# A change to a kernel

A Trainium2 kernel in raw Bass. Each change is traced through the code before it is run; then its result is given, and at the end why.

## The inputs

From the reference program:

~~~python
D_MODEL = 1024
BATCH = 1
SEQ = 512
DEPTH = 1
N_META = 16
GRID_W = 64
NA_WIN_ROWS = 8
NA_WIN_COLS = 16
NA_HEADS = 8
NA_HEAD_DIM = 64
NA_WIDTH = NA_HEADS * NA_HEAD_DIM
GLA_HEADS = 4
GLA_DK = 64
GLA_DV = 128
GLA_KW = GLA_HEADS * GLA_DK
GLA_VW = GLA_HEADS * GLA_DV
GLA_GATE_RANK = 16
GLA_GATE_TAU = 16.0
GLA_CHUNK = 64
MIX_WIDTH = NA_WIDTH + GLA_VW
IN_COLS = 3 * NA_WIDTH + 2 * GLA_KW + 2 * GLA_VW + 2 * GLA_GATE_RANK
D_FF = 2816
CONV_W = 3
RMS_EPS = 1e-6
N_HEADS = 8
HEAD_DIM = 64
ATTN_WIDTH = N_HEADS * HEAD_DIM
IDX_HEADS = 8
IDX_DIM = 64
TOPK_MAX = 256
Q_BLOCK = 128
CONV_CH = 512
CONV_WIDTH = 31
D_FF_2 = -(-8 * D_MODEL // (3 * 256)) * 256
N_MOD = 6
EPS = 1e-6
_drawn_inputs = setup_inputs
def setup_inputs(seed=0):
    out = dict(first_inputs(seed))
    for name, value in second_inputs(seed + 1).items():
        if name != "x":
            out[name + "_2"] = value
    return out
def setup_inputs(seed=0):
    import zlib
    import numpy as np
    out = dict(_drawn_inputs(seed))
    spreads = {}
    factors = {'ffn_conv_b': 3.201,
     'norm_mix_g_2': 8.0,
     'b_dw_2': 23.913,
     'conv_ln_g_2': 37.753,
     'conv_ln_b_2': 39.032,
     'norm_ffn_g_2': 8.0,
     'b_ada_2': 4.335,
     'norm_final_g_2': 7.697}
    for name, (base, spread) in spreads.items():
        noise = np.random.default_rng([zlib.crc32(name.encode()), seed]).standard_normal(out[name].shape)
        drawn = base * np.exp(spread * noise) if base else spread * noise
        out[name] = __import__('jax').numpy.asarray(drawn.astype(out[name].dtype))
    for name, factor in factors.items():
        out[name] = (out[name] * factor).astype(out[name].dtype)
    return out
~~~

## The kernel

This version passes the check below. Parts that the changes do not touch are left out, as marked.

~~~python
import numpy as np
import concourse.bass as bass
from concourse import mybir
from contextlib import ExitStack
F32 = mybir.dt.float32
F32R = mybir.dt.float32r
I32 = mybir.dt.int32
ALU = mybir.AluOpType
ACT = mybir.ActivationFunctionType
AX = mybir.AxisListType
P = 128
D = 1024
KD = D // P
SEQ = 512
META = 16
T = META + SEQ
EPS = 1e-6
GRID_W, GRID_R = 64, 8
NA_H, DH = 8, 64
GLA_H, DK, DV, CHUNK = 4, 64, 128, 64
NCHUNK = SEQ // CHUNK + 1
RANK = 16
ZW = 2 * RANK
DFF = 2816
JF = DFF // P
CONVF = 3
CONV_CH, CONV_W = 512, 31
NMOD = 6
UROW = 576
FT0 = 12
FT = T - FT0
TOPK = 128
TAKEN = -3e38
RING = 4
BLK = 8
ADA_RING = 5
ADA_EARLY = 40
VECS = [("mix_pre", 8), ("na_gain", 4), ("gate_bias", 4), ("gla_gain", 1), ("mix_post", 8),
        ("ffn_pre", 8), ("cw", 44 * CONVF), ("cb", 44), ("ffn_post", 8),
        ("mix2", 8), ("w_dw", 4 * CONV_W), ("b_dw", 4), ("ln_g", 4), ("ln_b", 4), ("ffn2", 8),
        ("b_ada", 48), ("final", 8), ("c", 8), ("eps", 1)]
VCOL = {}
_at = 0
for _n, _w in VECS:
    VCOL[_n] = _at
    _at += _w
NVEC = _at
UNITS = [("z", 1), ("q_gl", 2), ("k_gl", 2), ("v_gl", 4), ("mixed", 16), ("w_o", 8), ("ffn_in", 2 * JF), ("ffn_out", 24),
         ("u2", 8), ("qi2", 4), ("ki2", 1), ("q2", 4), ("k2", 4), ("v2", 4),
         ("ga2", 8), ("gb2", 8), ("proj2", 8), ("out2", 8), ("ffn_in2", 2 * JF), ("ffn_out2", 24)]
U0 = {}
_at = 0
for _n, _w in UNITS:
    U0[_n] = _at
    _at += _w
NUNIT = _at
T0 = {}
_at = 0
for _n, _w in UNITS:
    T0[_n] = _at
    _at += {"ffn_out": 8, "ffn_out2": 0, "proj2": 16, "out2": 0}.get(_n, _w)
# ... lines 62 to 68 stand in the diff
def na_places(a):
    c0, W = na_window(a)
    body, meta = (META, 0) if a < 2 else (0, 8 * W)
    bias = (0, 272, 288, 688)[a]
    return c0, W, body, meta, bias
def na_window(a):
    lo, hi = max(0, 16 * (a - 1)), min(GRID_W, 16 * (a + 2))
    return lo, hi - lo
def chunk_place(c):
    if c == 0:
        return 4, 0, META, 0
    return (c - 1) // 2, CHUNK * ((c - 1) % 2), CHUNK, META + CHUNK * (c - 1)
def conv_order():
    order = [(0, k) for k in range(14)]
    for j in range(3):
        first = [(j, k) for k in range(14, CONV_W)]
        second = [(j + 1, k) for k in range(14)]
        for i, op in enumerate(first):
            order.append(op)
            if i < len(second):
                order.append(second[i])
    return order + [(3, k) for k in range(14, CONV_W)]
def ada_by(j):
    return min(ADA_EARLY, ADA_RING + 5 * j // 3)
def gate_pieces(st):
    share = [4, 5] * 4 + [2, 2, 2, 2, 2, 2, 2, 2] + [3, 3, 2]
    first = 4 + sum(share[:st])
    return list(range(first, first + share[st]))
def build(nc, wstream, ada, hT, vecs, consts, masks, scanm, bias, up, out):
    ctx = ExitStack()
    with ctx:
        def sb(name, shape, at, dt=F32):
            return nc.alloc_sbuf_tensor_at(name, shape, dt, offset=at)
        class Signals(dict):
            def __missing__(self, name):
                self[name] = ctx.enter_context(nc.semaphore(name))
                return self[name]
        s = Signals()
        at = 16512
        h = sb("h", [P, KD, T], at); at += KD * T * 4
        U_AT = at
        uhi = sb("uhi", [P, KD, UROW], at, F32R)[:, :, 0:T]; at += KD * UROW * 4
        ulo = sb("ulo", [P, KD, UROW], at, F32R)[:, :, 0:T]; at += KD * UROW * 4
        xhi = sb("xhi", [P, KD, SEQ], U_AT + 512, F32R)
        xlo = sb("xlo", [P, KD, SEQ], U_AT + 512 + KD * SEQ * 4, F32R)
        raw = sb("raw", [P, RING, BLK * P], at)
        wlo = sb("wlo", [P, RING, BLK * P], at, F32R); at += RING * BLK * P * 4
        whi = sb("whi", [P, RING, BLK * P], at, F32R); at += RING * BLK * P * 4
        vec = sb("vec", [P, NVEC], at); at += -(-4 * NVEC // 64) * 64
        ident = sb("ident", [P, P], at); at += 512
        ones = sb("ones", [P, P], at); at += 512
        small = sb("small", [P, 160], at); at += 640
        A0 = -(-at // 64) * 64
        def arena(offset):
            return A0 + offset
        def v(name, k=0, n=1):
            return vec[:, VCOL[name] + k:VCOL[name] + k + n]
        csilu = small[:, 0:8]
        mod = small[:, 8:56]
        gm2 = small[:, 56:64]
        gf2 = small[:, 64:72]
# ... lines 130 to 347 left out
        def _(pe):
# ... lines 349 to 498 left out
            def piece(x):
                i, r = x // 4, x % 4
                n, t = U0["mixed"] + i, T0["mixed"] + i
                if r == 0:
                    unit_ready(n)
                    pe.wait_ge(s["evac_done"], t if i else t - 1)
                ins = product(G[:, 0], n % RING, [(k, k) for k in (2 * r, 2 * r + 1)], uhi, ulo, 0, T,
                              first=(r == 0), last=(r == 3), halves=None if MIXED[i][0] == "g" else ROWS4)
                if r == 3:
                    ins.then_inc(s["unit_used"], 1)
# ... lines 509 to 513 left out
            for x in range(4):
                piece(x)
# ... lines 516 to 518 left out
            for i in range(5):
# ... lines 520 to 522 left out
                if i < 4:
                    piece(4 + i)
            pe.wait_ge(s["kend_done"], 4)
            for i in range(5):
# ... lines 527 to 530 left out
                piece(8 + i)
            for i in range(NCHUNK - 1):
# ... lines 533 to 545 left out
                piece(13 + i)
# ... lines 547 to 579 left out
            piece(21)
            for i in range(5):
# ... lines 582 to 584 left out
                piece(22 + i)
            piece(27)
# ... lines 587 to 611 left out
                    pe.wait_ge(s["na_s"], st)
                else:
                    pe.wait_ge(s["gln_done"], 4)
                first = 8 * c0 + (META if a >= 2 else 0)
                for par in range(2):
                    last = pe.matmul(B4[:, par, 0:8 * W + META], qna[par * DH:(par + 1) * DH, hp, META + P * a:META + P * (a + 1)],
                                     kna[par * DH:(par + 1) * DH, hp, first:first + 8 * W + META], start=True, stop=True)
                last.then_inc(s["na_s_ps"], 1)
            def na_transposes(st):
                c0, W, body, meta, _bias = na_places(st % 4)
                nb = W // 16
                turned_free(st)
                pe.wait_ge(s["vna_done"], 1 + sum(st >= x for x in (5, 9, 13)))
                if st >= 12:
                    pe.wait_ge(s["meta_s_read"], 1)
                if st >= 13:
                    pe.wait_ge(s["meta_pt"], 1)
                for par in range(2):
                    pe.wait_ge(s["na_p"], 2 * st + par + 1)
                    for b in range(nb):
                        pe.transpose(B4[:, 2 + par, b * P:(b + 1) * P],
                                     sc[:, st % 3, par, body + b * P:body + (b + 1) * P], ident[:, :])
                    pe.transpose(B4[0:META, 2 + par, nb * P:(nb + 1) * P], sc[:, st % 3, par, meta:meta + META], ident[:, :])\
                        .then_inc(s["na_t_ps"], 1)
            def na_values(st):
                hp, a = st // 4, st % 4
                c0, W = na_window(a)
                nb = W // 16
                if a == 0 and hp >= 1:
                    pe.wait_ge(s["na_rb"], hp)
                if a == 0 and hp >= 2:
                    pe.wait_ge(s["na_div"], hp - 1)
                if st == 0:
                    pe.wait_ge(s["gln_done"], 3)
                pe.wait_ge(s["vna_done"], hp + 1)
                pe.wait_ge(s["na_pt0"], st + 1)
                pe.wait_ge(s["na_pt1"], st + 1)
                for b in range(nb + 1):
                    n, tile = (P, c0 // 16 + b) if b < nb else (META, 4)
                    for par in range(2):
                        hh = 2 * hp + par
                        last = pe.matmul(G[par * DH:(par + 1) * DH, 1, hp % 2, a * P:(a + 1) * P],
                                         vna[0:n, tile, hh * DH:(hh + 1) * DH], pt[0:n, st % 2, par, b * P:(b + 1) * P],
                                         start=(b == 0), stop=(b == nb))
                last.then_inc(s["na_o_ps"], 1)
            def na_factors(hp):
                pe.wait_ge(s["na_rinv"], hp + 1)
                if hp >= 1:
                    pe.wait_ge(s["na_div"], hp)
                for a in range(4):
                    last = pe.transpose(G[:, 1, (hp + 1) % 2, a * P:(a + 1) * P],
                                        rbn[:, 2 * a:2 * a + 2, :].rearrange("p a d -> p (a d)"), ident[:, :])
                last.then_inc(s["na_r_ps"], 1)
            def meta_turn():
                pe.wait_ge(s["na_o_scaled"], 1)
                for f in range(4):
                    last = pe.transpose(G[:, 0, 1, f * META:(f + 1) * META], metok[:, f * P:(f + 1) * P], ident[0:META, 0:META])
                last.then_inc(s["na_turned"], 1)
            pe.wait_ge(s["gln_done"], 2)
            values_by_token(0)
            for st in range(18):
# ... lines 673 to 687 stand in the diff
                if st in (5, 9, 13):
                    turned_free(st)
                    values_by_token((st - 1) // 4)
                if st == 12:
                    turned_free(st)
                    for par in range(2):
                        for hp in range(4):
                            last = pe.matmul(B4[0:META, 2 + par, hp * META:(hp + 1) * META],
                                             qna[par * DH:(par + 1) * DH, hp, 0:META],
                                             kna[par * DH:(par + 1) * DH, hp, 0:META], start=True, stop=True)
                    last.then_inc(s["meta_s_ps"], 1)
                if st == 13:
                    pe.wait_ge(s["meta_e"], 1)
                    for hh in range(NA_H):
                        last = pe.transpose(B4[0:META, 3, P + hh * META:P + (hh + 1) * META],
                                            msc[:, hh * META:(hh + 1) * META], ident[0:META, 0:META])
                    last.then_inc(s["meta_t_ps"], 1)
                if st == 14:
                    pe.wait_ge(s["meta_pt"], 1)
                    pe.wait_ge(s["evac_done"], T0["w_o"])
                    for hh in range(NA_H):
                        i = 4 * (hh % 2) + hh // 2
                        last = pe.matmul(G[0:META, 0, 0, hh * DH:(hh + 1) * DH], mpt[:, i * META:(i + 1) * META],
                                         vna[0:META, 4, hh * DH:(hh + 1) * DH], start=True, stop=True)
                    last.then_inc(s["meta_o_ps"], 1)
                if st == 16:
                    meta_turn()
            W2 = U0["w_o"]
            def mixed_blocks(x, blocks, first, last):
                for i, k in enumerate(blocks):
                    split_ready("mix", k - 4 if k >= 4 else k + 4)
                    ins = product(G[:, 1 - x], (W2 + x) % RING, [(k, k)], uhi, ulo, FT0, FT,
                                  first=(first and i == 0), last=(last and i == len(blocks) - 1))
                return ins
            unit_ready(W2 + 1)
            pe.wait_ge(s["meta_kept"], 1)
            mixed_blocks(1, (4, 5, 6, 7), True, False)
            pe.wait_ge(s["na_s"], 16)
            pe.wait_ge(s["na_acc"], 3)
            for x in range(2):
                pe.matmul(B4[:, x, 0:T // 2], ones[:, :], accn[:, x * (T // 2):(x + 1) * (T // 2)], start=True, stop=False)
            pe.wait_ge(s["na_sq"], 4)
            pe.matmul(B4[:, 0, META:T // 2], ones[:, :], sqn[:, 1, META:T // 2], start=False, stop=True)
            pe.matmul(B4[:, 1, 0:T // 2], ones[:, :], sqn[:, 1, T // 2:T], start=False, stop=True).then_inc(s["na_ss"], 1)
            unit_ready(W2)
            pe.wait_ge(s["na_div"], 4)
            mixed_blocks(0, (4, 5, 6, 7), True, False)
            for k in range(4):
                for x in range(2):
                    last = mixed_blocks(x, (k,), False, k == 3)
                    if k == 3:
                        last.then_inc(s["unit_used"], 1)
            for i in range(2, 7):
                fm_tile(U0["w_o"] + i, T0["w_o"] + i, FT0, FT, order=GLA_FIRST)
            n, t, hw = U0["w_o"] + 7, T0["w_o"] + 7, FT // 2
            unit_ready(n)
            tile_free(t)
            product(G[:, t % 2, 0:1], n % RING, [(k, k) for k in GLA_FIRST], uhi, ulo, FT0, hw).then_inc(s["tile_half"], 1)
            product(G[:, t % 2, 1:2], n % RING, [(k, k) for k in GLA_FIRST[:4]], uhi, ulo, FT0 + hw, hw, last=False)
            sum_half("mix_post", 0)
            product(G[:, t % 2, 1:2], n % RING, [(k, k) for k in GLA_FIRST[4:]], uhi, ulo, FT0 + hw, hw, first=False)\
# ... lines 749 to 890 left out
                    pe.wait_ge(s["ln_added"], 6)
                    pe.matmul(G[:, 0, 1, :], ones[:, :], lnt[:, 0, :], start=True, stop=True).then_inc(s["ln_ps"], 1)
            def gate_piece(x):
                quarter(*(("ga2", x // 4) if x < 32 else ("gb2", x // 4 - 8)), x % 4)
            def scores2(r):
                b, m = r // 4, r % 4
                if r >= 1:
                    pe.wait_ge(s["s2_read"], 2 * r)
                else:
                    pe.wait_ge(s["idx_acc"], 24)
                    pe.wait_ge(s["evac_done"], T0["k2"] + 4)
                for par in range(2):
                    last = pe.matmul(B4[:, par, 0:P * (b + 1)], q2[par * 64:(par + 1) * 64, m, P * b:P * (b + 1)],
                                     k2[par * 64:(par + 1) * 64, m, 0:P * (b + 1)], start=True, stop=True)
                last.then_inc(s["s2_ps"], 1)
            def transposes2(r):
                b = r // 4
                for par in range(2):
                    pe.wait_ge(s["p2_done"], 2 * r + par + 1)
                    if r >= 1:
                        pe.wait_ge(s["pt2_done"], 2 * r + par - 1)
                    for c in range(b + 1):
                        last = pe.transpose(G[:, par, 1, c * P:(c + 1) * P], S2[:, 2 * (r % 2) + par, c * P:(c + 1) * P], ident[:, :])
                    last.then_inc(s["t2_ps"], 1)
            def values2(r):
                b, m = r // 4, r % 4
                pe.wait_ge(s["pt2_done"], 2 * r + 2)
                if m == 0 and b >= 1:
                    pe.wait_ge(s["rb_done"], b)
                if m == 0 and b >= 2:
                    pe.wait_ge(s["al_done"], b - 1)
                for c in range(b + 1):
                    for par in range(2):
                        hh = 2 * m + par
                        last = pe.matmul(B4[par * 64:(par + 1) * 64, 2 + b % 2, m * P:(m + 1) * P],
                                         v2[:, c, hh * 64:(hh + 1) * 64], pt2[r % 2][:, par, c * P:(c + 1) * P],
                                         start=(c == 0), stop=(c == b))
                last.then_inc(s["o2_ps"], 1)
            def factors2(b):
                pe.wait_ge(s["rinv2"], b + 1)
                if b >= 1:
                    pe.wait_ge(s["al_done"], b)
                for m in range(4):
                    last = pe.transpose(B4[:, 2 + (b + 1) % 2, m * P:(m + 1) * P],
                                        rbc[:, 2 * m:2 * m + 2, :].rearrange("p a d -> p (a d)"), ident[:, :])
                last.then_inc(s["r2_ps"], 1)
            for x in range(3):
                gate_piece(x)
            scores2(0)
            pe.wait_ge(s["lnc_done"], 4)
            pe.wait_ge(s["lnv_read"], 1)
            pe.wait_ge(s["evac_done"], T0["v2"] + 4)
            for i in range(4):
                if i >= 2:
                    pe.wait_ge(s["v2_done"], i - 1)
                for f in range(4):
                    last = pe.transpose(G[:, i % 2, 1, f * P:(f + 1) * P], v2T[:, f, i * P:(i + 1) * P], ident[:, :])
                last.then_inc(s["v2_ps"], 1)
            gate_piece(3)
            pe.wait_ge(s["v2_done"], 4)
            for st in range(19):
# ... lines 952 to 968 stand in the diff
                unit_ready(n)
                if i == 0:
                    pe.wait_ge(s["cl_done"], 4)
                if i == 1:
                    pe.wait_ge(s["pt2_done"], 32)
                    pe.wait_ge(s["al_done"], 4)
                for ct in range(2):
                    x = 2 * i + ct
                    pe.wait_ge(s["evac_done"], T0["proj2"] + (x - 1 if i == 0 else x - 3))
                    last = product(proj_bank(x).unsqueeze(1), n % RING, [(4 * ct + k, k) for k in range(4)], hi, lo, 0, SEQ)
                    last.then_inc(s["proj_first" if ct == 0 else "unit_used"], 1)
            pe.wait_ge(s["evac_done"], T0["out2"] - 2)
            two_tiles(U0["out2"], T0["out2"], lambda k: pe.wait_ge(s["ml_done"], k + 1), mh, ml, W=SEQ,
                      free=lambda t: None)
            for i in range(2, 8):
                n, t = U0["out2"] + i, T0["out2"] + i
                unit_ready(n)
                residual_free("out2", i)
                if i < 7:
                    product(G[:, t % 2], n % RING, [(k, k) for k in range(KD)], mh, ml, 0, SEQ).then_inc(s["unit_used"], 1)
                else:
                    product(G[:, t % 2, 0:1], n % RING, [(k, k) for k in range(KD)], mh, ml, 0, HW).then_inc(s["tile_half"], 1)
                    product(G[:, t % 2, 1:2], n % RING, [(k, k) for k in range(4)], mh, ml, HW, HW, last=False)
                    sum_half("ffn2", 0)
                    product(G[:, t % 2, 1:2], n % RING, [(k, k) for k in range(4, KD)], mh, ml, HW, HW, first=False)\
                        .then_inc(s["unit_used"], 1)
            sum_half("ffn2", 1)
            ffn_in("ffn_in2", "ffn2", SEQ)
            mod_turned(5, ada_sum, G[:, :, 1, :])
            ffn_out("ffn_out2", lambda t: residual_free("ffn_out2", t - T0["ffn_out2"]))
        @block.scalar
        def _(act):
            rounded = [0]
            def hi_through(n):
                while rounded[0] <= min(n, NUNIT - 1):
                    m = rounded[0]
                    act.wait_ge(s[f"unit_in{m % RING}"], 16 * (m // RING) + 16)
                    act.activation(whi[:, m % RING, :], raw[:, m % RING, :], ACT.Copy).then_inc(s["unit_hi"], 1)
                    rounded[0] += 1
            def ln_and_exp():
                nc.scalar.preload_act_table_set("natural_log_exp_and_others")
            def square(norm, k, src):
                r, W = NORMS[norm]
                depth = square_depth(norm)
                if k >= depth:
                    if norm in ADDED:
                        act.wait_ge(s["sq_added"], added_before(norm) + k + 1 - depth)
                    else:
                        act.wait_ge(s["sq_used"], KD * unadded(norm) + k - 1)
                act.activation(scratch(norm)[0][:, k % depth, 0:W], src, ACT.Square).then_inc(s["sq_done"], 1)
            def root(norm):
                r, W = NORMS[norm]
                nh, hw = norm_halves(W)
                rstd = scratch(norm)[2]
                if norm in ADDED:
                    act.wait_ge(s["ss_ps"], ADDED.index(norm) + 1)
                else:
                    act.wait_ge(s["sq_used"], KD * (unadded(norm) + 1))
                act.activation(rstd[:, 0:W].rearrange("p (x w) -> p x w", x=nh), B4[:, 0:nh, 0:hw], ACT.Ln,
                               bias=v("eps"), scale=1.0 / D).then_inc(s["ln_done"], 1)
# ... lines 1029 to 1138 left out
            def after_piece(x):
                if x % 4 == 3:
                    i = x // 4
                    hi_through(U0["mixed"] + i + RING - 1)
                    if i == 4:
                        act.wait_ge(s["evac_done"], T0["mixed"] + 4)
                        act.activation(csilu, v("c", 0, 8), ACT.Silu).then_inc(s["csilu"], 1)
                        act.activation(sg[:, :, :], sg[:, :, :], ACT.Silu).then_inc(s["sg_done"], 1)
                        ln_and_exp()
            for x in range(4):
                after_piece(x)
            for i in range(5):
                n = P if i < 4 else META
                act.wait_ge(s["vgl_ps"], i + 1)
                act.activation(vgl[0:n, i, :], B4[0:n, i % 4, :], ACT.Copy).then_inc(s["vgl_done"], 1)
                if i < 4:
                    after_piece(4 + i)
            act.wait_ge(s["vgl_ps"], 5)
            for i in range(5):
                n = P if i < 4 else META
                act.wait_ge(s["kend_ps"], i + 1)
                act.activation(kendT[0:n, i, :], B4[0:n, (i + 1) % 4, :], ACT.Copy).then_inc(s["kendT_done"], 1)
                after_piece(8 + i)
            for x in range(13, 22):
                after_piece(x)
            for i in range(5):
                n, t0 = (P, META + P * i) if i < 4 else (META, 0)
                act.wait_ge(s["ogl_ps"], i + 1)
                for par in range(2):
                    ins = act.activation(oT[:, par:4:2, t0:t0 + n],
                                         G[:, 1, par, 0:2 * P].rearrange("p (a n) -> p a n", a=2)[:, :, 0:n], ACT.Copy)
                ins.then_inc(s["ogl_done"], 1)
                after_piece(22 + i)
            act.wait_ge(s["ogl_done"], 5)
            for hh in range(GLA_H):
                act.activation(gsq[:, hh, :], oT[:, hh, :], ACT.Square).then_inc(s["gsq_done"], 1)
            after_piece(27)
            for hh in range(GLA_H):
                act.wait_ge(s["gss_ps"], hh + 1)
                bank = G[:, 1, :, 0:T // 2] if hh == 2 else B4[:, 2 * (hh % 3 % 2):2 * (hh % 3 % 2) + 2, 0:T // 2]
                act.activation(grs[:, hh, :].rearrange("p (x w) -> p x w", x=2), bank, ACT.Ln,
                               bias=v("eps"), scale=1.0 / DV).then_inc(s["gln_done"], 1)
            def vna_evac(hp):
                act.wait_ge(s["vna_ps"], hp + 1)
                act.activation(vna[:, 0:4, hp * P:(hp + 1) * P], B4[:, 2, :].rearrange("p (a n) -> p a n", a=4), ACT.Copy)
                act.activation(vna[0:META, 4, hp * P:(hp + 1) * P], B4[0:META, 3, 0:P], ACT.Copy).then_inc(s["vna_done"], 1)
            def na_exp(st):
                hp, a = st // 4, st % 4
                W = na_window(a)[1]
                act.wait_ge(s["na_nmx"], st + 1)
                if a == 0 and hp >= 2:
                    act.wait_ge(s["na_rinv"], hp - 1)
                for par in range(2):
                    act.activation(sc[:, st % 3, par, 0:8 * W + META], sc[:, st % 3, par, 0:8 * W + META], ACT.Exp,
                                   bias=nmx[:, 2 * (st % 3) + par:2 * (st % 3) + par + 1],
                                   accum_out=row_sum[:, hp % 2, 2 * a + par:2 * a + par + 1]).then_inc(s["na_p"], 1)
            def na_pt_evac(st):
                nb = na_window(st % 4)[1] // 16
                act.wait_ge(s["na_t_ps"], 2 * st + 1)
                if st >= 2:
                    act.wait_ge(s["na_o_ps"], st - 1)
                act.activation(pt[:, st % 2, 0, 0:(nb + 1) * P], B4[:, 2, 0:(nb + 1) * P], ACT.Copy).then_inc(s["na_pt0"], 1)
            def na_factor_kept(hp):
                act.wait_ge(s["na_r_ps"], hp + 1)
                if hp >= 1:
                    act.wait_ge(s["na_div"], hp)
                act.activation(rbs[:, :], G[:, 1, (hp + 1) % 2, :], ACT.Copy).then_inc(s["na_rb"], 1)
            def na_square(hp):
                act.wait_ge(s["na_div"], hp + 1)
                if hp >= 2:
                    act.wait_ge(s["na_acc"], 1)
                act.activation(sqn[:, hp % 2, META:T], otT[:, hp, META:T], ACT.Square).then_inc(s["na_sq"], 1)
            vna_evac(0)
# ... lines 1212 to 1223 stand in the diff
                    act.activation(grs[:, :, :], grs[:, :, :], ACT.Exp, scale=-0.5).then_inc(s["grs_done"], 1)
                if st in (3, 7):
# ... lines 1226 to 1232 stand in the diff
                    act.activation(msc[:, :], msc[:, :], ACT.Exp).then_inc(s["meta_e"], 1)
                    act.wait_ge(s["meta_t_ps"], 1)
                if st in (5, 9, 13):
                    vna_evac((st - 1) // 4)
                if st == 13:
                    act.activation(mpt[:, :], B4[0:META, 3, P:2 * P], ACT.Copy).then_inc(s["meta_pt"], 1)
                if st in (14, 15):
                    act.wait_ge(s["unit_used"], U0["w_o"])
                    for k in (0, 1) if st == 14 else (2, 3):
                        act.wait_ge(s["ogl_out"], k + 1)
                        act.activation(uhi[:, 4 + k, :], oT[:, k, :], ACT.Copy).then_inc(s["uhi_done"], 1)
                if st in (6, 10, 14):
                    na_square((st - 6) // 4)
                if st == 16:
                    act.wait_ge(s["na_turned"], 1)
                    act.activation(otT[:, :, 0:META], G[:, 0, 1, 0:4 * META].rearrange("p (f n) -> p f n", f=4), ACT.Copy)\
                        .then_inc(s["meta_kept"], 1)
                    act.wait_ge(s["meta_kept"], 1)
                    act.activation(sqm[:, :, :], otT[:, :, 0:META], ACT.Square).then_inc(s["meta_sq"], 1)
                if st in (5, 9, 13, 17):
                    na_factor_kept((st - 5) // 4)
            na_square(3)
            act.wait_ge(s["na_ss"], 1)
            act.activation(rstdn[:, :].rearrange("p (x w) -> p x w", x=2), B4[:, 0:2, 0:T // 2], ACT.Ln,
                           bias=v("eps"), scale=1.0 / 512).then_inc(s["na_ln"], 1)
            act.wait_ge(s["na_ln"], 1)
            act.activation(rstdn[:, :], rstdn[:, :], ACT.Exp, scale=-0.5).then_inc(s["na_rstd"], 1)
            for f in range(4):
                act.wait_ge(s["na_u"], f + 1)
                act.activation(uhi[:, f, :], sqn[:, f % 2, :], ACT.Copy).then_inc(s["uhi_done"], 1)
            ln_and_exp()
            for i in range(7):
                t = T0["w_o"] + i
                evac("w_o", i, m1[:, i, :], W=FT, ahead=0)
                act.wait_ge(s["evac_done"], t + 1)
                square("mix_post", i, m1[:, i, :])
                hi_through(U0["w_o"] + i + RING - 1)
            t = T0["w_o"] + 7
            for half in range(2):
                cols = slice(FT // 2 * half, FT // 2 * (half + 1))
                if half == 0:
                    act.wait_ge(s["tile_half"], HALVED.index("mix_post") + 1)
                else:
                    act.wait_ge(s["unit_used"], U0["w_o"] + 8)
                square_half("mix_post", half, G[:, t % 2, half, 0:FT // 2])
                act.activation(m1[:, 7, cols], G[:, t % 2, half, 0:FT // 2], ACT.Copy)\
                    .then_inc(s["half_step" if half == 0 else "evac_done"], 1)
                hi_through(U0["w_o"] + 7 + RING - 1)
                root_half("mix_post", half)
            for k in range(KD):
                act.wait_ge(s["h_done"], k + 1)
                square("ffn_pre", k, h[:, k, FT0:T])
                act.activation(uhi[:, k, 0:FT], h[:, k, FT0:T], ACT.Copy, scale=v("ffn_pre", k)).then_inc(s["uhi_done"], 1)
            root("ffn_pre")
            def ffn_act(p):
                x = p % 3
                for n in (U0["ffn_in"] + 2 * p, U0["ffn_in"] + 2 * p + 1):
                    tile_ready(n)
                    hi_through(n + RING - 1)
                act.wait_ge(s["conv_done"], 2 * p + 2)
# ... lines 1293 to 1499 left out
        def _(dve):
# ... lines 1501 to 1643 left out
            def after_piece(x):
                if x % 4 < 3:
                    return
                i = x // 4
                kind, m = MIXED[i]
                dve.wait_ge(s["unit_used"], U0["mixed"] + i + 1)
                if kind == "g":
                    normed(sg[:, m, :], G[:, 0])
                elif kind == "v":
                    if m >= 2:
                        dve.wait_ge(s["vna_ps"], m - 1)
                    evac_columns(i, vT[:, m % 2, :])
                else:
                    evac_columns(i, (qna if kind == "q" else kna)[:, m, :])
            for x in range(13):
                after_piece(x)
            dve.memset(S[:, 0, 0, :, :], 0.0)
            link(dve.memset(S[:, 1, NCHUNK - 1, :, :], 0.0))
            for i in range(NCHUNK - 1):
# ... lines 1663 to 1671 left out
                after_piece(13 + i)
            dve.wait_ge(s["gmask_in"], 16)
            link(dve.memset(Amat[:, :, :], 0.0))
            for i in range(5):
# ... lines 1676 to 1681 left out
                        if d == 1:
                            link(last)
                        last = dve.copy_predicated(
                            Amat[0:n, i % 2, 256 * par:256 * par + 256].rearrange("p (a c) -> p a c", a=2)[:, :, 0:n],
                            gmask[0:n, d, 0:n].unsqueeze(1).broadcast_to([n, 2, n]),
                            B4[0:n, 2 * (i % 2) + par, 256 * d:256 * d + 256].rearrange("p (a c) -> p a c", a=2)[:, :, 0:n])
                last.then_inc(s["amat_done"], 1)
                after_piece(21 + i)
            after_piece(26)
            after_piece(27)
            def gla_output(hh):
                dve.wait_ge(s["grs_done"], 1)
                dve.wait_ge(s["sg_done"], 1)
                link(dve.scalar_tensor_tensor(oT[:, hh, :], oT[:, hh, :], v("gla_gain"), grs[:, hh, :],
                                              ALU.mult, ALU.mult))
                dve.tensor_tensor(oT[:, hh, :], oT[:, hh, :], sg[:, hh, :], ALU.mult).then_inc(s["ogl_out"], 1)
            def na_soft(st):
                hp, a = st // 4, st % 4
                c0, W, body, meta, first = na_places(a)
                b = st % 3
                N = 8 * W + META
                if a == 0:
                    dve.wait_ge(s[f"bias_in{hp % 2}"], 16 * (hp // 2) + 16)
                dve.wait_ge(s["na_s_ps"], st + 1)
                if st >= 3:
                    dve.wait_ge(s["na_t_ps"], 2 * (st - 2))
                dve.scalar_tensor_tensor(sc[:, b, :, 0:N], B4[:, 0:2, 0:N], DH ** -0.5, biasn[:, hp % 2, :, first:first + N],
                                         ALU.mult, ALU.add).then_inc(s["na_s"], 1)
                dve.wait_ge(s["na_s"], st + 1)
                dve.tensor_reduce(nmx[:, 2 * b:2 * b + 2], sc[:, b, :, 0:N], AX.X, ALU.max, negate=True)\
                   .then_inc(s["na_nmx"], 1)
            def na_pt_copy(st):
                nb = na_window(st % 4)[1] // 16
                dve.wait_ge(s["na_t_ps"], 2 * st + 2)
                if st >= 2:
                    dve.wait_ge(s["na_o_ps"], st - 1)
                dve.tensor_copy(pt[:, st % 2, 1, 0:(nb + 1) * P], B4[:, 3, 0:(nb + 1) * P]).then_inc(s["na_pt1"], 1)
            def na_inverse(hp):
                dve.wait_ge(s["na_p"], 8 * (hp + 1))
                link(dve.reciprocal(rinv, row_sum[:, hp % 2, :]))
                if hp >= 1:
                    dve.wait_ge(s["na_r_ps"], hp)
                dve.tensor_copy(rbn[:, :, :], rinv.unsqueeze(2).broadcast_to([P, 8, DH])).then_inc(s["na_rinv"], 1)
            def na_divide(hp):
                dve.wait_ge(s["na_rb"], hp + 1)
                dve.wait_ge(s["na_o_ps"], 4 * (hp + 1))
                dve.tensor_tensor(otT[:, hp, META:T].rearrange("p (r c) -> p c r", r=GRID_R),
                                  G[:, 1, hp % 2, :].rearrange("p (c r) -> p c r", r=GRID_R),
                                  rbs[:, :].rearrange("p (c r) -> p c r", r=GRID_R), ALU.mult).then_inc(s["na_div"], 1)
            def na_add(hp):
                dve.wait_ge(s["na_sq"], hp + 1)
                a = accn[:, META:T]
                if hp >= 2:
                    dve.wait_ge(s["na_acc"], 1)
                dve.tensor_tensor(a, sqn[:, 0, META:T] if hp == 1 else a, sqn[:, hp % 2, META:T], ALU.add).then_inc(s["na_acc"], 1)
            def gla_low(k):
                dve.wait_ge(s["uhi_done"], SPLITS["mix"] + k + 1)
                dve.tensor_tensor(ulo[:, 4 + k, :], oT[:, k, :], uhi[:, 4 + k, :].bitcast(F32), ALU.subtract)\
                   .then_inc(s["ulo_done"], 1)
            for st in range(18):
# ... lines 1742 to 1748 stand in the diff
                if st == 13:
                    dve.wait_ge(s["meta_s_ps"], 1)
                    ms = msc.rearrange("p (h k) -> p h k", h=NA_H)
                    dve.tensor_scalar(msc.rearrange("p (a n) -> p a n", a=2), B4[0:META, 2:4, 0:64],
                                      DH ** -0.5, None, ALU.mult).then_inc(s["meta_s_read"], 1)
                    dve.wait_ge(s["meta_s_read"], 1)
# ... lines 1755 to 1764 stand in the diff
                    na_inverse(st // 4 - 1)
                if st in (11, 15):
                    na_add(st // 4 - 1)
                if st == 15:
                    link(dve.tensor_reduce(mx[0:META].rearrange("p (b a) -> p a b", a=2),
                                           ms.rearrange("p (a b) k -> p a b k", a=2), AX.X, ALU.add))
                    link(dve.reciprocal(mx[0:META], mx[0:META]))
                    dve.wait_ge(s["meta_o_ps"], 1)
                    dve.tensor_tensor(metok[:, :].rearrange("p (h e) -> p h e", h=NA_H),
                                      G[0:META, 0, 0, :].rearrange("p (h e) -> p h e", h=NA_H),
                                      mx[0:META].unsqueeze(2).broadcast_to([META, NA_H, DH]), ALU.mult)\
                       .then_inc(s["na_o_scaled"], 1)
                    gla_low(0)
                    gla_low(1)
                if st == 16:
                    gla_low(2)
                    gla_low(3)
            dve.wait_ge(s["meta_sq"], 1)
            dve.tensor_reduce(accn[:, 0:META], sqm[:, :, :].rearrange("p f n -> p n f"), AX.X, ALU.add).then_inc(s["na_acc"], 1)
            na_divide(3)
            dve.wait_ge(s["na_rstd"], 1)
            for f in range(5):
                if f < 4:
                    if f >= 2:
                        dve.wait_ge(s["ulo_done"], SPLITS["mix"] + 4 + f - 1)
                    dve.scalar_tensor_tensor(sqn[:, f % 2, :], otT[:, f, :], v("na_gain", f), rstdn[:, :], ALU.mult, ALU.mult)\
                       .then_inc(s["na_u"], 1)
                if f >= 1:
                    q = f - 1
                    dve.wait_ge(s["uhi_done"], SPLITS["mix"] + 4 + q + 1)
                    dve.tensor_tensor(ulo[:, q, :], sqn[:, q % 2, :], uhi[:, q, :].bitcast(F32), ALU.subtract)\
                       .then_inc(s["ulo_done"], 1)
            for k in range(1, KD - 1):
                add_square("mix_post", k)
            dve.wait_ge(s["half_step"], HALF_SQUARED["mix_post"] + 2)
            dve.wait_ge(s["rstd_done"], 2)
            for k in range(KD + 2):
                if k < KD:
                    if k >= 2:
                        dve.wait_ge(s["h_done"], k - 1)
                    dve.scalar_tensor_tensor(ub2[:, k % 2, 0:FT], m1[:, k, 0:FT], v("mix_post", k), rstd2[:, 0:FT],
                                             ALU.mult, ALU.mult).then_inc(s["normed"], 1)
                if 1 <= k <= KD:
                    q = k - 1
                    dve.wait_ge(s["normed"], q + 1)
                    dve.tensor_tensor(h[:, q, FT0:T], h[:, q, FT0:T], ub2[:, q % 2, 0:FT], ALU.add).then_inc(s["h_done"], 1)
                if k >= 2:
                    q = k - 2
                    dve.wait_ge(s["uhi_done"], SPLITS["ffn_pre"] + q + 1)
                    dve.scalar_tensor_tensor(ulo[:, q, 0:FT], h[:, q, FT0:T], v("ffn_pre", q), uhi[:, q, 0:FT].bitcast(F32),
                                             ALU.mult, ALU.subtract).then_inc(s["ulo_done"], 1)
            dve.wait_ge(s["ulo_done"], SPLITS["ffn_pre"] + KD)
            dve.wait_ge(s["rstd_done"], 3)
            def take(p, half):
                n, t = U0["ffn_in"] + 2 * p + half, T0["ffn_in"] + 2 * p + half
                dve.wait_ge(s["unit_used"], n + 1)
                if p >= 3:
                    dve.wait_ge(s["conv_done"], 2 * p - 5 + half)
                dve.tensor_tensor((av, ag)[half][:, p % 3, 0:FT].rearrange("p (x w) -> p x w", x=2), G[:, t % 2, 0:2, 0:FT // 2],
                                  rstdf[:, :].rearrange("p (x w) -> p x w", x=2), ALU.mult).then_inc(s["evac_done"], 1)
# ... lines 1825 to 1993 left out
            def soft2(r):
# ... lines 1995 to 1997 left out
                x, ps = S2[:, 2 * (r % 2):2 * (r % 2) + 2, 0:W], B4[:, 0:2, 0:W]
# ... lines 1999 to 2001 left out
                link(dve.scalar_tensor_tensor(ps, mask, -1e30 if b else 1.0, ps, ALU.mult, ALU.add))
                if r >= 2:
                    dve.wait_ge(s["t2_ps"], 2 * r - 2)
                for par in range(2):
                    dve.scalar_tensor_tensor(x[:, par, :], dtab[:, 384 - P * b:384 - P * b + W], 2.0 ** -(2 * m + par + 1), ps[:, par, :],
# ... lines 2007 to 2212 left out
~~~

## The check

Each version is built for the chip and then run in the instruction-level simulator with its race detector on. The run must end, and the outputs must be finite and agree with the reference within bounds. A version can fail by a data race, a semaphore race, a deadlock, NaN or inf, wrong values, a read of memory that it has not written, or a refusal by the build. The simulator fills memory that was never written with NaN and refuses most reads of bytes that still belong to an earlier tile.

## Change 1, to the kernel above

~~~diff
--- before.py
+++ after.py
@@ -62,7 +62,7 @@
 MIXED = [("g", 0), ("g", 1), ("g", 2), ("g", 3), ("q", 0), ("k", 0), ("v", 0),
          ("q", 1), ("k", 1), ("v", 1), ("q", 2), ("k", 2), ("v", 2), ("q", 3), ("k", 3), ("v", 3)]
 GLA_PIECES = 28
-NA_SHARE = [3, 2, 3, 2, 3, 3, 2, 3, 2, 3, 3, 3, 2, 2, 0, 0, 0, 0]
+NA_SHARE = [4, 2, 2, 4, 2, 2, 4, 2, 2, 4, 2, 2, 2, 2, 0, 0, 0, 0]
 def na_pieces(st):
     first = GLA_PIECES + sum(NA_SHARE[:st])
     return list(range(first, first + NA_SHARE[st]))
@@ -673,15 +673,11 @@
                 ps = na_pieces(st)
                 if st < 16:
                     na_scores(st)
-                for x in ps[0:1]:
-                    piece(x)
                 if 1 <= st <= 16:
                     na_transposes(st - 1)
-                for x in ps[1:2]:
-                    piece(x)
                 if 2 <= st <= 17:
                     na_values(st - 2)
-                for x in ps[2:3]:
+                for x in ps:
                     piece(x)
                 if st in (5, 9, 13, 17):
                     na_factors((st - 5) // 4)
@@ -952,17 +948,15 @@
                 ps = gate_pieces(st)
                 if 1 <= st < 16:
                     scores2(st)
-                for x in ps[0:2]:
-                    gate_piece(x)
                 if 1 <= st <= 16:
                     transposes2(st - 1)
-                for x in ps[2:4]:
-                    gate_piece(x)
                 if 2 <= st <= 17:
                     values2(st - 2)
+                for x in ps[0:3]:
+                    gate_piece(x)
                 if st >= 5 and st % 4 == 1:
                     factors2(st // 4 - 1)
-                for x in ps[4:]:
+                for x in ps[3:]:
                     gate_piece(x)
             for i in range(8):
                 n, hi, lo = U0["proj2"] + i, (ch, ah)[i % 2], (cl, al)[i % 2]
@@ -1212,12 +1206,8 @@
             act.wait_ge(s["gln_done"], 4)
             for st in range(18):
                 ps = na_pieces(st)
-                for x in ps[0:1]:
-                    after_piece(x)
                 if 1 <= st <= 16:
                     na_pt_evac(st - 1)
-                for x in ps[1:2]:
-                    after_piece(x)
                 if st < 16:
                     na_exp(st)
                 if st == 0:
@@ -1226,7 +1216,7 @@
                     act.wait_ge(s["na_s"], st + 1)
                     hp = st // 4 + 2
                     act.dma_start(biasn[:, hp % 2, :, :], bias[:, hp, :, :]).then_inc(s[f"bias_in{hp % 2}"], 16)
-                for x in ps[2:3]:
+                for x in ps:
                     after_piece(x)
                 if st == 13:
                     act.wait_ge(s["meta_s"], 1)
@@ -1742,7 +1732,9 @@
                 ps = na_pieces(st)
                 if st < 16:
                     na_soft(st)
-                for x in ps[0:1]:
+                if 1 <= st <= 16 and st != 13:
+                    na_pt_copy(st - 1)
+                for x in ps if st != 13 else ():
                     after_piece(x)
                 if 1 <= st <= 4:
                     gla_output(st - 1)
@@ -1755,10 +1747,10 @@
                     link(dve.tensor_reduce(mx[0:META], ms, AX.X, ALU.max))
                     dve.tensor_tensor(ms, ms, mx[0:META].unsqueeze(2).broadcast_to([META, NA_H, META]), ALU.subtract)\
                        .then_inc(s["meta_s"], 1)
-                if 1 <= st <= 16:
+                if st == 13:
                     na_pt_copy(st - 1)
-                for x in ps[1:3]:
-                    after_piece(x)
+                    for x in ps:
+                        after_piece(x)
                 if st in (6, 10, 14):
                     na_divide(st // 4 - 1)
                 if st in (4, 8, 12, 16):
~~~

### Trace

1. Hunks in order.
- `NA_SHARE`: redistributes pieces 28 to 63 over the NA steps on PE, ACT and DVE.
- PE NA loop: all pieces (into `G[:, 0]`) move behind `na_transposes` (B4 banks 2, 3) and `na_values` (`G[:, 1]`). Semaphores: `evac_done`, `unit_used`, `na_t_ps`, `na_o_ps`.
- PE gate loop: `ps[0:3]` go behind `values2`, and `ps[3:]` behind `factors2`.
- ACT: `after_piece` goes behind `na_pt_evac`, `na_exp` and the bias DMA.
- DVE: `na_pt_copy` moves ahead of the evacuations and `gla_output`, except at st 13, where it and the pieces follow the meta block.

2. Do the shares still cover every piece? Old: 3+2+3+2+3+3+2+3+2+3+3+3+2+2 = 36. New: 4+2+2+4+2+2+4+2+2+4+2+2+2+2 = 36. 28+36 = 64 = 16 units of 4. No step holds more than 4, and the new loops run over all of `ps` where the old slices stopped at 3, so the 4-piece steps lose nothing.

3. The new placement is st0 28-31, st1 32-33, st2 34-35, st3 36-39, st4 40-41, st5 42-43, st6 44-47, st7 48-49, st8 50-51, st9 52-55, st10 56-57, st11 58-59, st12 60-61, st13 62-63. Units finish as follows: 7 (q1) st0, 8 (k1) st2, 9 (v1) st3, 10 (q2) st5, 11 (k2) st6, 12 (v2) st8, 13 (q3) st9, 14 (k3) st11, 15 (v3) st13.
Is anything consumed too early? `na_scores(4)` wants q1 and k1 (st2). `na_scores(8)` wants q2 and k2 (st6), and `na_scores(12)` wants q3 and k3 (st11). `values_by_token` at st 5, 9 and 13 wants v1 (st3), v2 (st8) and v3 (st13, with pieces ahead of the call on PE). Each producer precedes its consumer in PE order, so none of the waits on these evacuations needs a piece that PE issues later. The score helper's first lines are left out.

4. Can a piece wait for an evacuation that waits for PE? A piece with r == 0 waits for `evac_done` of the previous unit. At st3, piece 36 needs unit 8, evacuated by DVE at st2. Ahead of that evacuation DVE runs `na_soft(2)` (`na_s_ps` 3, from PE's `na_scores(2)`) and `na_pt_copy(1)` (`na_t_ps` 4, from `na_transposes(1)`). PE issues both at st2 ahead of its pieces. Middle case st6: DVE needs `na_t_ps` 12 from `na_transposes(5)` before evacuating unit 11, and PE issues it ahead of pieces 44-47. No step finishes one unit and begins the next, so no same-step wait of this kind exists.

5. `na_pt_copy(st-1)` also waits for `na_o_ps` st-2. At st6 that is 4, from `na_values(3)` on PE at st5. `na_values(4)` at st6 waits for `na_pt1` 5 from DVE st5, `na_pt0` 5 from ACT st5, and `na_rb` 1. The last comes from `na_factor_kept(0)` at the end of ACT st5, fed by `na_factors(0)` on PE st5 and `na_inverse(0)` on DVE st4. All lie an iteration back or earlier on their queues.

6. St 13 is the delicate one. PE's `na_transposes(12)` waits for `meta_s_read` 1, and DVE's `na_pt_copy(12)` waits for `na_t_ps` 26. With the copy ahead of the meta block this would be a cycle. The exclusion `st != 13` keeps it behind `.then_inc(s["meta_s_read"], 1)`. DVE st13 runs `na_soft(13)`, the meta read (`meta_s_ps` from PE st12), copy(12), then evacuation of unit 15. PE reaches pieces 62, 63 after transposes(12) and values(11), and then `values_by_token(3)`. ACT does `na_pt_evac(12)`, which needs `na_t_ps` 25; that hangs only on `meta_s_read`, which DVE gives without ACT's st13 work. Then ACT exponentiates `msc` after `meta_s`, and waits for `meta_t_ps`, which PE issues after `values_by_token(3)`. No cycle. At st12, copy(11) comes from `na_transposes(11)`, which has no meta wait.

7. Is ACT's later rounding of weights starving PE? `after_piece` of unit i rounds through i+3. Unit 9, started at st3, was rounded after unit 6 (piece 27). Unit 11 at st6 follows unit 8's call at ACT st2. Unit 13 at st9 follows unit 10's call at st5, and unit 15 at st12 follows unit 12's at st8. Each is iterations ahead. The `unit_in` wait of unit i+3 needs slot user i-1, which is already used. The low-half producer is in omitted lines.

8. Could an earlier evacuation overwrite live data? v1 now goes to `vT[:, 1]` at DVE st3, with v0 in slot 0. v2 goes to slot 0 at st8 behind `vna_ps` 1, v3 to slot 1 behind `vna_ps` 2 (PE st5). q and k rows are separate by m. One thing stays open: v1's write used to follow `gla_output(3)` and now precedes `gla_output(2)`, k1's used to follow `gla_output(1)` and now precedes it, and q1 is written at st0. That matters only if `vT`, `kna` or `qna` overlaps `sg`, `oT` or `grs`. The placements are left out; no printed line shows an overlap.
Likewise `na_pt_copy(0)` now precedes `gla_output(0)`. ACT already writes `pt[:, st % 2, 0]` at that time with no `ogl_out` wait, which speaks against an overlap with the GLA inputs.

9. PSUM. Pieces use `G[:, 0]`; values and factors use `G[:, 1]`; transposes use B4 2 and 3. The PSUM page's rule is that two engines on one bank and quadrant need a semaphore between them. DVE reads of `G[:, 0]` are followed by the r == 0 `evac_done` wait, and the DVE read waits for `unit_used`. B4 2/3: `vna_evac(1)` is followed by transposes(5), which wait for `vna_done` 2. At st14, meta values into `G[0:META, 0, 0]` wait for `evac_done` T0["w_o"], covering unit 15. An open accumulation in `G[:, 0]` across steps is undisturbed, since its bank gets no other `start=True` until st14.

10. Other DVE and ACT waits: `na_divide(0)` at st6 needs `na_rb` 1 and `na_o_ps` 4 (both st5), and ACT's `na_square(0)` at st6 needs `na_div` 1, which comes after DVE's evacuation of unit 11. PE's pieces 44-47 do not need ACT beyond step 7. The bias DMA keeps its `na_s` wait. `gla_output` keeps `grs_done`, given at ACT st0.

11. Gate loop. Steps 0 to 7 hold 4 or 5 pieces: st5 26-30, st7 35-39; then twos, and 3, 3, 2. `transposes2(st-1)` and `values2(st-2)` now run before this step's pieces. They wait for `p2_done` of st-1 and `pt2_done` of st-2. A cycle needs a consumer that gives one of these, or the `rb_done` or `al_done` that `values2` also waits for, only after evacuating a unit finished in step st. Those consumer loops are left out and unchanged; by the pipeline's shape those products belong to iteration st-1, whose pieces are already issued.
Does moving ps[3] behind `factors2` matter? Factors run at st 5, 9, 13 and 17. At st5 the unit ends at 27 = ps[1], still before; at 9 and 13 both pieces precede, and at 17 all three do. So no unit end crosses the factors. `values2` writes B4 2/3 and transposes write `G[:, par, 1]`, each with its own waits; the bank of `quarter` is unseen.

12. Weighing: no printed wait becomes unmeetable and no printed buffer loses its guard. The riskiest new access is DVE's earlier `na_pt_copy`, closed by its `na_t_ps` and `na_o_ps` waits and by the st 13 exception. Remaining doubt lies in the unseen arena overlaps (a race) and unseen gate consumers (a deadlock). The forecast is a pass.

Verdict before the run: it passes the check (chance of passing: 84 in 100).

### Result

The version passed the check. It also gave the right result on a Trainium2 chip.

## Why change 1 passed

A near version deadlocked:

~~~text
DeadlockException: Deadlock detected!
simulate(): machine quiescent with 17 timeline(s) still parked — deadlock:
  core 0 I-10787: parked on SemWait { wait: SyncWait { sync_type: semaphore, id: 160, ant_name: Some("na_t_ps"), wait_mode: sem_ge_imm, wait_value: Some(25), wait_reg: None }, receive_overhead_ns: 4 }
  core 0 I-12616: parked on SemWait { wait: SyncWait { sync_type: semaphore, id: 117, ant_name: Some("unit_used"), wait_mode: sem_ge_imm, wait_value: Some(25), wait_reg: None }, receive_overhead_ns: 11 }
[cut]
~~~

From that version to this one:

~~~diff
--- before.py
+++ after.py
@@ -1735,5 +1735,5 @@
                 if 1 <= st <= 16 and st != 13:
                     na_pt_copy(st - 1)
-                for x in ps:
+                for x in ps if st != 13 else ():
                     after_piece(x)
                 if 1 <= st <= 4:
@@ -1750,4 +1750,6 @@
                 if st == 13:
                     na_pt_copy(st - 1)
+                    for x in ps:
+                        after_piece(x)
                 if st in (6, 10, 14):
                     na_divide(st // 4 - 1)
~~~

The most fragile place is DVE step 13. Its pieces are 62 and 63, and `after_piece(63)` waits for `unit_used` at `U0["mixed"] + 16` = 9 + 16 = 25. PE now issues pieces 62 and 63 behind `na_transposes(12)`, which waits for `meta_s_read` 1. Only DVE's meta block at step 13 gives that increment. So DVE must run the meta block before it evacuates piece 63.

The lines that keep this order are `for x in ps if st != 13 else ():` and the second loop, behind `na_pt_copy(st - 1)`, which follows the meta block.

The near version had the plain `for x in ps:` ahead of the meta block. Its message fits: a wait for `unit_used` 25 is DVE's wait for unit 15, and a wait for `na_t_ps` 25 (2 × 12 + 1) is ACT's `na_pt_evac(12)`, held by the missing transposes. The message names no engines and is cut, so PE parked on `meta_s_read` is likely, not printed.

In the kernel before the change, piece 62 alone came before the meta block, and `after_piece` returns at once when `x % 4 < 3`; piece 63 came after it.

The rule comes from the code: an in-order queue must not wait for work that needs its own later increment.

The trace in hindsight. Step 6 decided it: it sets DVE's order as meta read, copy(12), evacuation of unit 15, and PE's pieces 62 and 63 after `na_transposes(12)`. Its worked counterexample is the copy ahead of the meta block; the cycle through the early evacuation, which the near version ran into, is not spelled out, and step 12 names the copy as the riskiest access.

Steps 7, 8 and 11 rested on left-out lines: the low-half producer, the arena placements, and the gate consumers with the bank of `quarter`. Step 11's "by the pipeline's shape" is a guess. The simulator pass settles those doubts for the check; on the chip the result came out right.

To carry over. When pieces of work move behind a step that waits on another engine, check at every special step that the other engine gives that increment before it waits for those same pieces to finish.
